# A change to a kernel

A Trainium2 kernel in raw Bass. Each change is traced through the code before it is run; then its result is given, and at the end why.

## The inputs

From the reference program:

~~~python
D_MODEL = 1024
BATCH = 1
SEQ = 256
DEPTH = 1
D_MIX = D_MODEL
D_MLSTM = D_MIX // 2
D_DIFF = D_MIX - D_MLSTM
ML_HEADS = 4
ML_HD = D_MLSTM // ML_HEADS
CONV_W = 4
CHUNK = 128
DA_HEADS = 4
DA_VD = D_DIFF // DA_HEADS
DA_QD = DA_VD // 2
Q_BLOCK = 128
REL_BUCKETS = 32
REL_MAX_DIST = 128
N_GROUPS = 4
EXP_PER_GROUP = 8
N_EXPERTS = N_GROUPS * EXP_PER_GROUP
TOP_K_FINE = 2
D_FF_EXP = 512
EPS = 1e-6
SUBLN_EPS = 1e-5
IN_COLS = 3 * D_MLSTM + 3 * D_DIFF
DEPTH_2 = 2
SSD_D_INNER = D_MODEL
SSD_HEADDIM = 64
SSD_HEADS = SSD_D_INNER // SSD_HEADDIM
SSD_GROUPS = 2
SSD_HPG = SSD_HEADS // SSD_GROUPS
SSD_STATE = 128
SSD_CONV = 4
SSD_CHUNK = 128
SSD_CONV_DIM = SSD_D_INNER + 2 * SSD_GROUPS * SSD_STATE
RET_HEADS = 4
RET_QK_DIM = 128
RET_HEAD_V = D_MODEL // RET_HEADS
RET_CHUNK = 128
ROPE_BASE = 10000.0
ATT_Q_HEADS = 16
ATT_KV_HEADS = 2
ATT_GROUP = ATT_Q_HEADS // ATT_KV_HEADS
ATT_HEAD_DIM = D_MODEL // ATT_Q_HEADS
WINDOW = 128
ATT_BLOCK = 128
N_BRANCH = 3
D_FF = 2816
def setup_inputs(seed=0):
    out = dict(first_inputs(seed))
    for name, value in second_inputs(seed + 1).items():
        if name != "x":
            out[name + "_2"] = value
    return out
def setup_inputs(seed=0):
    import zlib
    import numpy as np
    out = dict(_drawn_inputs(seed))
    spreads = {}
    factors = {'b_rg': 2.87, 'attn_sinks_2': 6.082}
    for name, (base, spread) in spreads.items():
        noise = np.random.default_rng([zlib.crc32(name.encode()), seed]).standard_normal(out[name].shape)
        drawn = base * np.exp(spread * noise) if base else spread * noise
        out[name] = __import__('jax').numpy.asarray(drawn.astype(out[name].dtype))
    for name, factor in factors.items():
        out[name] = (out[name] * factor).astype(out[name].dtype)
    return out
~~~

## The kernel

This version passes the check below. Parts that the changes do not touch are left out, as marked.

~~~python
from contextlib import ExitStack, contextmanager
import math
import concourse.bass as bass
import numpy as np
from concourse import mybir
P = 128
T = 256
TT = T // P
D = 1024
KT = D // P
UNIT = 2048
SLOTS = 6
BANKS = 8
# ... lines 14 to 27 left out
FF = 2816
FT = FF // P
# ... lines 30 to 34 left out
ATT_D = 64
# ... lines 36 to 41 left out
AHEAD_UNITS = 2
END_AHEAD = AHEAD_UNITS + 1
HI_BUFFERS = AHEAD_UNITS + 1
# ... lines 45 to 48 left out
WHOLE_UNITS = 2
# ... lines 50 to 52 left out
FIRST = [("g2", KT), ("convw", 16), ("convb", 4), ("mnorm", 4), ("mskip", 4), ("wgate", 12 * GATE_ROWS),
# ... lines 54 to 59 left out
    out, at = {}, 0
# ... lines 61 to 64 left out
def place(jobs, banks):
    where, uses = {}, [0] * banks
# ... lines 67 to 70 left out
        assert name not in where, name
        where[name] = (b, uses[b])
# ... lines 73 to 103 left out
    "pe": [("xturned", 4)]}
def ffn_in_jobs(f):
    return [f"{f}.in.{i}" for i in range(WHOLE_UNITS)] + [f"{f}.in.{i}.{n}" for i in range(WHOLE_UNITS, FT) for n in "ab"]
# ... lines 107 to 112 stand in the diff
              + [f"rq.{t}" for t in range(2)] + [f"rk.{t}" for t in range(2)]
              + [f"rv.{n}.{t}" for n in range(2) for t in range(2)]
              + [f"rg.{n}.{t}" for n in range(2) for t in range(2)]
# ... lines 116 to 122 left out
              + [f"as.0.{kv}.{i}" for i in range(2) for kv in range(2)] + ["g.0.1"]
              + [f"as.1.{kv}.{i}" for i in range(3) for kv in range(2)]
              + ["g.0.2"] + [f"as.1.{kv}.3" for kv in range(2)] + ["g.0.3"]
# ... lines 126 to 132 stand in the diff
assert len(LAYER_JOBS) % BANKS == 0
MIX_SPLIT = ([f"{r}.{i}" for r in ("rq", "rk") for i in range(2)]
             + [f"{r}.{n}.{i}" for r in ("rv", "rg") for n in range(2) for i in range(2)] + [f"xbc.{i}" for i in range(6)])
END_SPLIT = ([f"{a}.{b}.{i}" for b in (1, 2) for a in ("g", "b") for i in range(4)]
             + [f"mx.out.{n}.{i}" for n in range(2) for i in range(2)])
END_HOME = [(6, None, 4, 5)[j % 4] for j in range(14)] + [4, 3, 5, 6, None, 4]
END_READ = (["b.0.1", "b.0.2", "ap.1.1.1.1", "ap.1.1.1.1"] + END_SPLIT[:10]
            + ["g.2.2", "g.2.3", "g.2.3", "b.2.0", "b.2.1", "b.2.2"])
MID_SPLIT = (("z.0", "zT", "xbc.3"), ("z.1", "ro", "rkT.1"), ("z.2", "columns", "dt"), ("z.3", "xdt", "xbc.4"),
# ... lines 142 to 147 left out
SPLIT_BEFORE = {"f1": 0, "mx": FFN_SPLITS, "mid": FFN_SPLITS + len(MIX_SPLIT),
                "end": FFN_SPLITS + len(MIX_SPLIT) + len(MID_SPLIT),
                "f2": FFN_SPLITS + len(MIX_SPLIT) + len(MID_SPLIT) + len(END_SPLIT)}
SPLITS = SPLIT_BEFORE["f2"] + FFN_SPLITS
def row_units(name, jobs):
    return [(f"{name}.0", None), (f"{name}.1", jobs)]
def ffn_units(f):
    return ([(f"{f}.in.{i}", f"{f}.in.{i}" if i < WHOLE_UNITS else f"{f}.in.{i}.b") for i in range(FT)]
            + [(f"{f}.out.{i}", None if i < FT // 2 - 1 else f"{f}.out.1.1") for i in range(FT // 2)])
LAYER_UNITS = (ffn_units("f1") + row_units("rq", "rq.1") + row_units("rk", "rk.1")
# ... lines 158 to 164 stand in the diff
TWICE = 15
LAYER_SLOTS = [i % SLOTS if i < TWICE else 0 if i == TWICE else (i - 1) % SLOTS for i in range(len(LAYER_UNITS))]
FIRST_SLOTS = [i % SLOTS for i in range(len(FIRST_UNITS))]
class Banks:
    def __init__(self, full_sems, free_sems, jobs, base, l=None):
        self.full_sems, self.free_sems, self.base, self.l = full_sems, free_sems, base, l
        self.where, self.uses = place(jobs, BANKS)
    def bank(self, job):
        return self.where[job][0]
# ... lines 174 to 177 left out
    def full(self, job):
        return self.full_sems[self.bank(job)]
    def free(self, job):
        return self.free_sems[self.bank(job)]
    def filled(self, job):
        return self.full(job), self.count(job, 1)
    def drained(self, job):
        return self.free(job), self.count(job, 1)
    def claim(self, pe, job):
        b, use = self.where[job]
        if self.base[b] + use:
            pe.wait_ge(self.free(job), self.count(job, 0))
# ... lines 190 to 195 left out
    def __init__(self, landed_sems, parts_sem, units, slots, base, parts_base, B, l=None):
        self.landed_sems, self.parts_sem, self.base, self.B, self.l = landed_sems, parts_sem, base, B, l
# ... lines 198 to 200 left out
        self.index = {n: i for i, n in enumerate(self.names)}
        self.per = [slots.count(s) for s in range(SLOTS)]
        parts = [n for n in self.names if self.ends[n] is None]
# ... lines 204 to 229 left out
        self.make, self.prefix, self.per, self.l, self.before = make, prefix, per, l, before
# ... lines 231 to 238 left out
    def at(self, name, k=1):
        self.asked[name] = max(k, self.asked.get(name, 0))
        n = k + self.before.get(name, 0)
        assert n > 0, name
        return self.sem(name), (n if self.l is None else self.l * self.per.get(name, 1) + n)
# ... lines 244 to 253 left out
        self.where = {n: (engine, [i + 1 for i, other in enumerate(flat) if other == n])
                      for engine, flat in self.flat.items() for n in flat}
# ... lines 256 to 264 left out
    def at(self, name, k=1):
        engine, counts = self.where[name]
        return self.sems[engine], counts[k - 1]
# ... lines 268 to 282 left out
def split(ap, n):
    return ap.rearrange("p (n b) -> p n b", n=n)
class Memory:
    def __init__(self, area):
        self.area, self.at, self.high = area, 0, 0
    def take(self, n):
        ap = self.area[:, self.at:self.at + n]
        self.at += n
        self.high = max(self.high, self.at)
        return ap
def square_sums(act, x, scratch, sums, landed, flag):
    for t in range(TT):
        act.wait_ge(landed[t], 16)
        act.activation(scratch[:, t, :], x[:, t, :], ACT.Square, scale=D ** -0.5, accum_out=sums[:, t:t + 1]).then_inc(flag(), 1)
# ... lines 297 to 314 left out
        job, c, tokens = names[2 * t + odd], slice(4 * odd, 4 * odd + 4), slice(t * P, (t + 1) * P)
        eng.wait_ge(*B.filled(job))
        bank = split(ps[B.bank(job)][:], 4)
# ... lines 318 to 324 left out
    for job in names:
        pe.wait_ge(*B.drained(job))
def project_columns(pe, B, U, ps, ring, job, unit, moving, ready=None):
# ... lines 328 to 354 left out
    at = BLOCKS[block].index(u) * UNIT
    sp.dma_start(m.expert_slots[slot_of(u)], experts[quad, block, :, at:at + UNIT]).then_inc(landed[landing(u)], 16)
def load_units(sp, U, ring, source, ring_read=None, after_first=None, wait_too=None):
# ... lines 358 to 360 left out
        before = U.before(i)
# ... lines 362 to 369 left out
def first_scalar(act, step, m, ps, B, U, F):
# ... lines 371 to 383 left out
    def columns(name, i):
# ... lines 385 to 420 left out
        for st, lo, hi in ((0, 0, T), (1, T, T + P)):
# ... lines 422 to 438 left out
    def gate(i):
        job = f"z.{i}"
        act.wait_ge(*B.filled(job))
        act.activation(m.ez[:, 2 * i:2 * i + 2, :], split(ps[B.bank(job)][:], 2), ACT.Tanh, scale=0.5).then_inc(B.free(job), 1)
    def whole(c, scale):
# ... lines 444 to 479 left out
        job = f"n2.{i}"
        eng.wait_ge(*(F.at("xturned", i + 1) if t == 0 else B.filled(job)))
        dst, bank = m.hT[:, 2 * i:2 * i + 2, t * P:(t + 1) * P], half_of(ps, B, job, t)
        ins = copy(dst, bank, ACT.Copy) if odd else copy(dst, bank)
# ... lines 484 to 497 left out
def first_vector(dve, step, m, ps, B, U, F, M):
# ... lines 499 to 514 left out
    dve.tensor_tensor(m.xlo_first_r, m.xT, m.hT_r.bitcast(F32), ALU.subtract).then_inc(F["x_lo"], 1)
# ... lines 516 to 537 left out
    gate = ps[B.bank("gates")]
# ... lines 539 to 563 left out
        job = f"bc.{i}"
        dve.wait_ge(*B.filled(job))
        spread_and_mask(dve, split(ps[B.bank(job)][:], 2), m.me[:, 2 * i:2 * i + 2, :], m.c["mask"], B.free(job))
    scale = 64 ** -0.5
# ... lines 568 to 570 left out
        job = f"ds0.{c}"
# ... lines 572 to 613 left out
        job = f"num.{t}"
# ... lines 615 to 620 left out
        job = f"daT.{i}"
# ... lines 622 to 629 left out
        job = f"hT.{i}"
# ... lines 631 to 661 left out
        job = f"ydT.{i}"
# ... lines 663 to 691 left out
        ins = dve.scalar_tensor_tensor(out=out, in0=padded[:, j:j + T], scalar=w[:, j:j + 1], in1=out,
                                       op0=ALU.mult, op1=ALU.add)
# ... lines 694 to 698 left out
        ins = dve.scalar_tensor_tensor(out=out, in0=padded[:, j:j + T], scalar=w[:, j:j + 1], in1=out,
                                       op0=ALU.mult, op1=ALU.add)
# ... lines 701 to 703 left out
def spread_and_mask(dve, bank, out, mask, flag):
    both = mask.unsqueeze(1).to_broadcast([P, 2, P])
# ... lines 706 to 709 left out
    step(dve.tensor_reduce(stat, x, AX.X, ALU.add, negate=True))
    step(dve.tensor_scalar(stat, stat, 1.0 / width, None, ALU.mult))
    dve.tensor_tensor(x, x, bc(stat, list(x.shape)), ALU.add).then_inc(flag, 1)
def first_tensor(pe, m, ps, B, U, F):
    ident = m.c["ident"]
    ring = m.ring
# ... lines 716 to 745 left out
    for job in ("c.1", "v.0", "v.1", "qd.0"):
# ... lines 747 to 767 left out
        mm = pe.matmul(ps[B.bank("gates")][0:GATE_ROWS, 0:T], wgate[:, k, :], src[:, k % 4, :], start=k == 0, stop=k == 11)
# ... lines 769 to 813 left out
        job = f"num.{t}"
# ... lines 815 to 830 left out
        job = f"daT.{i}"
# ... lines 832 to 844 left out
        job = f"dout.{t}"
# ... lines 846 to 854 left out
    parts = first_unit("z.1", KT)
# ... lines 856 to 863 left out
        parts = first_unit(f"out.{n}.{u}", KT // 2)
# ... lines 865 to 912 left out
    bank = ps[B.bank(job)]
# ... lines 914 to 918 left out
        mm = pe.matmul(ps[B.bank(job)][:, k * T:(k + 1) * T], ident[0:n, first + k:first + k + 1].to_broadcast([n, P]),
                       rows[0:n, :], start=True, stop=True)
# ... lines 921 to 928 left out
    bank, chosen, before, ones = ps[B.bank("rank")], m.r.chosen, m.c["before"], m.c["ones"][:, 0:P]
# ... lines 930 to 945 left out
        ins = dve.scalar_tensor_tensor(out=r.lg[:, t, :], in0=ps[B.bank("route")][:, t * 36:(t + 1) * 36],
                                       scalar=m.ss[:, t:t + 1], in1=m.p["broute"], op0=ALU.mult, op1=ALU.add)
# ... lines 948 to 952 left out
    full = [P, TT, GROUPS, PER_GROUP]
# ... lines 954 to 959 left out
    step(dve.scalar_tensor_tensor(out=r.le, in0=r.hot1, scalar=NEG, in1=r.le, op0=ALU.mult, op1=ALU.add))
# ... lines 961 to 970 left out
    bank = ps[B.bank("rank")]
    step(dve.scalar_tensor_tensor(out=r.rank, in0=bank[:, 0:64].rearrange("p (t e) -> p t e", t=TT), scalar=1.0,
                                  in1=r.chosen, op0=ALU.add, op1=ALU.mult))
    dve.tensor_reduce(r.most, bank[:, 64:96], AX.X, ALU.max).then_inc(B.free("rank"), 1)
    step(dve.tensor_scalar(r.ranks[:, :, 0:EXPERTS], r.rank, m.c["first"][:, 0:1], None, ALU.subtract))
    moe_select(dve, m, m.sel, 0).then_inc(M["sel"], 1)
    for t in range(TT):
        ins = dve.tensor_tensor(r.ranks[:, t, EXPERTS:PASSES * EXPERTS].rearrange("p (q e) -> p q e", q=PASSES - 1),
                                r.rank[:, t, :].unsqueeze(1).to_broadcast([P, PASSES - 1, EXPERTS]),
                                bc(m.c["first"][:, 1:], [P, PASSES - 1, EXPERTS]), ALU.subtract)
    step(ins)
    dve.wait_ge(*B.drained("rank"))
    step(dve.tensor_tensor(r.over, bc(r.most, [P, PASSES]), m.c["first"], ALU.is_ge))
# ... lines 984 to 1001 left out
        ins = dve.tensor_copy(r.gates[:, t, EXPERTS:].rearrange("p (q e) -> p q e", q=PASSES - 1),
                              r.gates[:, t, 0:EXPERTS].unsqueeze(1).to_broadcast([P, PASSES - 1, EXPERTS]))
# ... lines 1004 to 1012 left out
assert sorted(u for block in BLOCKS for u in block) == list(range(LOADS))
# ... lines 1014 to 1034 left out
    at = turn * QUAD
# ... lines 1036 to 1038 left out
        ins = dve.tensor_tensor(o[:, t], m.c["slot"].rearrange("p (e s) -> p e s", e=QUAD),
                                bc(cols[:, t, :], [P, QUAD, CAP]), ALU.is_equal)
# ... lines 1041 to 1078 left out
def moe_scalar(act, m, ps, M):
    raise_ahead(act, M, "scalar")
    turns = act.value_load(m.r.turns_i[0:1, 0:1], min_val=QUADS, max_val=QUADS * PASSES)
    with act.Fori(0, turns) as i:
# ... lines 1083 to 1089 left out
        act.activation(m.hidT, ps[TURN][:], ACT.Copy).then_inc(M["hidT"], 1)
        for n in range(2):
            act.wait_ge(M["used"], (i + 1) * LOADS + DOWN_UNIT + 4 * (n + 1))
            act.activation(m.ym[:, n * 512:(n + 1) * 512], ps[DOWN + n][:], ACT.Copy).then_inc(M["rows"], 1)
# ... lines 1094 to 1102 left out
def moe_tensor(pe, m, ps, F, M, landed):
# ... lines 1104 to 1115 left out
    with pe.Fori(0, turns) as i:
        pe.wait_ge(M["hidden"], since(i))
        for first, bank in ((0, GATE), (UP_UNIT, UP)):
            for k in range(KT):
                if bank == GATE and k % 4 == 0:
                    pe.wait_ge(M["columns"], i * 2 + k // 4 + 1)
# ... lines 1122 to 1157 left out
def moe_loads(sp, m, B, U, F, M, landed, experts):
    sp.sem_inc(M["used"], LOADS)
    def load(u, quad):
        expert_load(sp, m, landed, experts, u, quad)
    def load_when_read(turn, units, quad):
# ... lines 1163 to 1165 left out
        else:
            sp.dma_start(m.expert_pairs[slot_of(units[0]) // 2], experts[quad, BLOCKS.index(units)]).then_inc(
# ... lines 1168 to 1184 left out
    sp.wait_ge(*B.filled("hT.1"))
# ... lines 1186 to 1216 left out
def unit_hi(act, m, U, F, names, j, his):
# ... lines 1218 to 1220 left out
    act.activation(his[j % len(his)], m.ring[U.slot(names[j])], ACT.Copy).then_inc(F["unit_hi"], 1)
def unit_lo(dve, m, U, F, f, names, j, his):
    slot = U.slot(names[j])
    dve.wait_ge(*F.at("unit_hi", SPLIT_BEFORE[f] + j + 1))
    dve.tensor_tensor(m.ring_r[slot], m.ring[slot], his[j % len(his)].bitcast(F32), ALU.subtract).then_inc(
        F["unit_lo"], 1)
def unit_parts(pe, m, U, F, f, names, j, his, k):
    pe.wait_ge(*F.at("unit_lo", SPLIT_BEFORE[f] + j + 1))
    return [v.rearrange("p (k n) -> p k n", k=k) for v in (his[j % len(his)], m.ring_r[U.slot(names[j])])]
def split_columns(pe, B, ps, job, parts, moving, ready=None):
    for c in range(2):
        mm = column_half(pe, B, ps, job, parts, moving, c, ready)
    mm.then_inc(B.full(job), 1)
def column_half(pe, B, ps, job, parts, moving, c, ready=None):
# ... lines 1235 to 1243 left out
def wide_columns(pe, B, ps, jobs, parts, both):
    for c, job in enumerate(jobs):
        B.claim(pe, job)
        bank = ps[B.bank(job)]
        hi, lo = [w[:, :, c * P:(c + 1) * P] for w in parts]
        pe.matmul(bank[:], hi[:, 0, :], both[:, 0, :], start=True, stop=False)
        for k in range(KT):
            pe.matmul(bank[:, 0:T], lo[:, k, :], both[:, k, 0:T], start=False, stop=False)
# ... lines 1252 to 1257 stand in the diff
    for c in range(2):
        if between and c == 1:
# ... lines 1260 to 1279 left out
        job = f"{f}.n.{i}"
# ... lines 1281 to 1290 left out
def ffn_tensor(pe, m, ps, B, U, F, f):
    units = ffn_unit_names(f)
    split_units = ffn_split_names(f)
    jobs = [f"{f}.in.{i}" for i in range(WHOLE_UNITS)]
# ... lines 1295 to 1300 left out
    whole_half(pe, B, U, ps, m, jobs[0], units[0], 1, [B.drained(f"{f}.n.{i}") for i in range(4)])
    whole_half(pe, B, U, ps, m, jobs[1], units[1], 1)
    pe.wait_ge(*F.at("x_lo", FFN_BEFORE[f] + TT))
    for i in range(WHOLE_UNITS, FT):
        parts = unit_parts(pe, m, U, F, f, split_units, i - WHOLE_UNITS, m.whi_r, KT)
        wide_columns(pe, B, ps, [f"{f}.in.{i}.{n}" for n in "ab"], parts, m.both_r)
    def out_matmuls(parts, kk, n, t):
        job = f"{f}.out.{n}.{t}"
# ... lines 1309 to 1317 left out
    for i in range(held_from):
        parts = unit_parts(pe, m, U, F, f, split_units, FT + i - WHOLE_UNITS, m.whi_r, 2)
        for kk in (2 * i, 2 * i + 1):
            pe.wait_ge(*F.at("ffn_hid", sofar(f, FT) + kk + 1))
# ... lines 1322 to 1326 left out
    pe.wait_ge(*F.at("ffn_hid", sofar(f, FT) + FT))
# ... lines 1328 to 1335 left out
def ffn_scalar(act, step, m, ps, B, U, F, f, gain, next_unit, next_columns, written=None):
# ... lines 1337 to 1340 left out
    for i in range(FT):
# ... lines 1342 to 1348 left out
        else:
            act.wait_ge(*F.at("ffn_hid", sofar(f, FT) + i - 1))
            for n, out in (("a", e), ("b", m.xn[:, i % 2, 0:T])):
                job = f"{f}.in.{i}.{n}"
                act.wait_ge(*B.filled(job))
                act.activation(out, ps[B.bank(job)][:, T:2 * T], ACT.Copy).then_inc(F["ffn_half"], 1)
# ... lines 1355 to 1365 left out
def ffn_columns_scalar(act, m, ps, B, F, f, gain, t):
    for i in (1, 3):
        job = f"{f}.n.{i}"
        act.wait_ge(*turned(B, F, f, i, t))
        bank = half_of(ps, B, job, t)
# ... lines 1371 to 1373 left out
        ins.then_inc(F["whole_act"] if t == 0 else B.free(job), 1)
def ffn_parts_scalar(act, m, B, F, f):
    for t in range(TT):
        tokens = slice(t * P, (t + 1) * P)
        if t == 0:
            act.wait_ge(*F.at("whole", FFN_BEFORE[f] + 2))
            act.wait_ge(*F.at("whole_act", FFN_BEFORE[f] + 2))
# ... lines 1381 to 1383 left out
        act.activation(m.both_r[:, :, tokens], m.hfull[:, :, tokens], ACT.Copy).then_inc(F["x_hi"], 1)
# ... lines 1385 to 1387 left out
def bridge_scalar(act, m, ps, B, F, f, next_columns, written=None):
    for n, t in OUT_ORDER:
        job = f"{f}.out.{n}.{t}"
        act.wait_ge(*B.filled(job))
        act.activation(m.xn[:, t, n * 512:(n + 1) * 512], ps[B.bank(job)][:], ACT.Square, scale=D ** -0.5,
                       accum_out=m.halves[:, n, t:t + 1]).then_inc(F[f"{f}.pss"], 1)
# ... lines 1394 to 1399 left out
def ffn_vector(dve, step, m, ps, B, U, F, f, gain, post, next_unit, next_columns, post_landed=None, written=None):
# ... lines 1401 to 1404 left out
    for i in range(FT):
# ... lines 1406 to 1408 left out
        if i < WHOLE_UNITS:
            job = f"{f}.in.{i}"
            dve.wait_ge(*F.at("ffn_silu", sofar(f, FT) + i + 1))
            dve.tensor_tensor(e, e, ps[B.bank(job)][:, T:2 * T], ALU.mult).then_inc(B.free(job), 1)
            dve.wait_ge(*B.drained(job))
        else:
            u = m.xn[:, i % 2, 0:T]
            for k, (n, out) in enumerate((("a", e), ("b", u))):
                job = f"{f}.in.{i}.{n}"
                dve.wait_ge(*F.at("ffn_half", sofar(f, 2 * (FT - WHOLE_UNITS)) + 2 * (i - WHOLE_UNITS) + k + 1))
# ... lines 1419 to 1434 left out
        job, c = f"{f}.n.{i}", slice(2 * i, 2 * i + 2)
# ... lines 1436 to 1445 left out
def bridge_vector(dve, m, ps, B, F, f, post, weight, next_columns, written=None):
# ... lines 1447 to 1450 left out
        job = f"{f}.out.{n}.{t}"
# ... lines 1452 to 1473 left out
def bridge_pool(pool, step, m, F, f, last=False):
# ... lines 1475 to 1495 left out
def mix_tensor(pe, m, ps, B, U, F):
    ident, ring = m.c["ident"], m.ring
    moving = [x.rearrange("p t k n -> p k t n") for x in (m.mh_r, m.mhlo_r)]
    def high_rows_ahead(job, parts, t, held, hi_ready, lo_ready):
        bank, hi, lo = ps[B.bank(job)][:], held[0], held[1]
# ... lines 1501 to 1510 left out
    def part_rows(job, parts, u, t, held, ready=None, between=None):
# ... lines 1512 to 1523 left out
    def split_rows(jobs, f, units, j, his, held, ready=None):
# ... lines 1525 to 1645 left out
    def ssd_out(i):
# ... lines 1647 to 1649 left out
        for c in range(2):
            for s in range(2):
                for e in range(2):
                    h = 4 * i + 2 * c + e
                    lo, n = (0, T) if s == 0 else (P, P)
# ... lines 1655 to 1658 left out
    pe.wait_ge(*F.at("cs_copies", 3))
# ... lines 1660 to 1708 left out
    def branch(b):
# ... lines 1710 to 1721 left out
        pe.wait_ge(*F.at("end_lo", b))
        for i in range(4):
# ... lines 1724 to 1729 stand in the diff
    def attend(t):
        pe.wait_ge(*F.at("ap", t + 1))
# ... lines 1732 to 1762 left out
def mid_unit_scalar(act, m, B, U, F, j):
# ... lines 1764 to 1766 left out
    act.activation(m.mid_r[j], m.ring[U.slot(name)], ACT.Copy).then_inc(F["unit_hi"], 1)
def mix_columns_scalar(act, m, ps, B, F, t):
    for i in range(4):
# ... lines 1770 to 1774 left out
        ins.then_inc(F["mx.hi"], 1)
def mix_scalar(act, step, m, ps, B, U, F, next_unit, next_columns):
# ... lines 1777 to 1782 left out
    act.activation(m.wdt_r[0], lp["wdt"], ACT.Copy).then_inc(F["wdt_hi"], 1)
    for j in range(NEXT_UNITS["f1"], 6):
        unit(j)
    for n in range(2):
        for t in range(TT):
# ... lines 1788 to 1792 left out
            act.activation(m.rv[:, t, n * 512:(n + 1) * 512], ps[B.bank(job)][:], ACT.Copy).then_inc(B.free(job), 1)
# ... lines 1794 to 1801 left out
    for i in range(6):
# ... lines 1803 to 1807 left out
        act.activation(m.xpad[:, 2 * i:2 * i + 2, 3:], split(ps[B.bank(job)][:], 2), ACT.Copy).then_inc(B.free(job), 1)
# ... lines 1809 to 1811 left out
        for n in (2 * i, 2 * i + 1):
            ins = act.activation(m.xc[:, n, :], m.xpad[:, n, 0:T], ACT.Identity, bias=lp["convb"][:, n:n + 1],
                                 scale=lp["convw"][:, 4 * n:4 * n + 1])
        ins.then_inc(F["tap"], 1)
    for name, n in (("rqT", 0), ("rkT", 1)):
        for i in range(2):
            job = f"{name}.{i}"
            act.wait_ge(*B.filled(job))
            act.activation(m.rT[:, n, 2 * i:2 * i + 2, :], split(ps[B.bank(job)][:], 2),
                           ACT.Copy).then_inc(B.free(job), 1)
    mid(1)
    for lo, hi in CONV_PARTS:
        act.wait_ge(*F.at("conv", hi))
        act.activation(m.xc[:, lo:hi, :], m.xc[:, lo:hi, :], ACT.Silu).then_inc(F["xc"], 1)
# ... lines 1826 to 1829 left out
    act.activation(m.drow[2][0:16, :], m.drow[2][0:16, :], ACT.Ln, bias=1.0).then_inc(F["dt_ln"], 1)
# ... lines 1831 to 1837 left out
    for g in range(SSD_G):
        job = f"cb.{g}"
        act.wait_ge(*B.filled(job))
        act.activation(m.cb[:, g, :], ps[B.bank(job)][:, 0:3 * P], ACT.Copy).then_inc(B.free(job), 1)
# ... lines 1842 to 1853 left out
    act.activation(m.omean, m.ov, ACT.Copy, scale=-1.0 / T).then_inc(F["o_mean"], 1)
# ... lines 1855 to 1860 left out
    def decay(i):
        act.wait_ge(*B.drained(f"sbc.{i}"))
        for k in range(2):
            h = 2 * i + k
            for s, lo, hi in ((0, 0, T), (1, T, T + P)):
                e = m.sw[:, h % 8, lo:hi]
                act.activation(e, e, ACT.Exp, bias=m.dcol[:, 32 + s * 16 + h:33 + s * 16 + h]).then_inc(F["decay"], 1)
    def queries(i):
        job = f"aq.{i}"
        act.wait_ge(*B.filled(job))
        act.activation(m.aq[:, 2 * i:2 * i + 2, :], split(ps[B.bank(job)][:], 2), ACT.Copy,
                       scale=ATT_D ** -0.5).then_inc(B.free(job), 1)
# ... lines 1873 to 1888 left out
    act.activation(m.akv, ps[B.bank("akv")][:], ACT.Copy).then_inc(B.free("akv"), 1)
    mid(9)
    for i in range(6, 8):
        decay(i)
    queries(3)
# ... lines 1894 to 1899 stand in the diff
        elif b == 2:
            act.wait_ge(*F.at("ysum", i + 1))
        for k in range(2):
            n = b * KT + 2 * i + k
            ins = act.activation(gates_of(m, i)[:, k, :], ps[B.bank(job)][:, k * T:(k + 1) * T], ACT.Tanh,
                                 bias=m.hbg[:, n:n + 1], scale=0.5)
        ins.then_inc(B.free(job), 1)
    gate(0, 0)
    mid(11)
    for i in range(4):
        job = f"rT.{i}"
        act.wait_ge(*B.filled(job))
        for k in range(2):
            n = 2 * i + k
            ins = act.activation(m.yret[:, n, :], ps[B.bank(job)][:, k * T:(k + 1) * T], ACT.Copy,
                                 scale=lp["gret"][:, n:n + 1])
        ins.then_inc(B.free(job), 1)
    act.wait_ge(*B.filled("avT"))
    act.activation(m.akv[:, T:2 * T], ps[B.bank("avT")][:, 0:T], ACT.Copy).then_inc(B.free("avT"), 1)
    act.wait_ge(*F.at("ssd_gated", 4))
    act.activation(m.ysum, m.zT, ACT.Square).then_inc(F["ssd_squares"], 1)
# ... lines 1921 to 1937 left out
    gate(0, 2)
    mid(14)
    mid(15)
    gate(0, 3)
# ... lines 1942 to 1944 left out
    step(act.activation(m.srs, m.srs, ACT.Ln))
    act.activation(m.srs, m.srs, ACT.Exp, scale=-0.5).then_inc(F["ssd_rs"], 1)
# ... lines 1947 to 1955 stand in the diff
        if t == 1:
            gate(1, 0)
        for kv in range(2):
            for j in range(2):
                for s in range(t + 1):
# ... lines 1961 to 1981 stand in the diff
def gates_of(m, i):
    at = 2 * ((i + 2) % 4)
    return m.sg[:, at:at + 2, :]
def turned_probs(eng, m, ps, B, F, t, kv, j, s):
    job = f"ap.0.{kv}.{j}" if t == 0 else f"ap.1.{kv}.{j}.{s}"
    eng.wait_ge(*B.filled(job))
    if t:
        for k in range(2):
            eng.wait_ge(*B.filled(f"ao.0.{k}"))
    n = (kv * 2 + j) * (t + 1) + s
    dst = m.pT[:, n * 512:(n + 1) * 512]
    if (j + s) % 2:
        eng.activation(dst, ps[B.bank(job)][:], ACT.Copy).then_inc(B.free(job), 1)
# ... lines 1995 to 1999 left out
def mix_columns_vector(dve, step, m, ps, B, F, t):
    for i in range(4):
        job = f"mx.n.{i}"
        dve.wait_ge(*F.at("mx.hi", 4 * t + i + 1))
# ... lines 2004 to 2009 left out
def mix_vector(dve, step, m, ps, B, U, F, next_unit, next_columns):
# ... lines 2011 to 2064 left out
    for at in (32, 64, 96):
        dve.tensor_copy(cs[at:at + 16, :], cs[0:16, :]).then_inc(F["cs_copies"], 1)
# ... lines 2067 to 2138 left out
    def feature_sums():
# ... lines 2140 to 2142 left out
        dve.tensor_tensor(m.srs, m.ysum[:, 0, :], m.ysum[:, 1, :], ALU.add).then_inc(F["ssd_sq"], 1)
# ... lines 2144 to 2183 left out
    def probabilities(t):
# ... lines 2185 to 2187 left out
        step(dve.tensor_tensor(m.asum[:, c], m.asum[:, c], m.asink[:, c], ALU.add))
        step(dve.reciprocal(m.asum[:, c], m.asum[:, c]))
        for h in range(0, ATT_H, 8):
# ... lines 2191 to 2201 stand in the diff
            step(dve.scalar_tensor_tensor(out=s, in0=s, scalar=1.0, in1=m.srs.unsqueeze(1).to_broadcast([P, 2, T]),
                                          op0=ALU.add, op1=ALU.mult))
            dve.tensor_tensor(y, bank, s, ALU.mult).then_inc(B.free(job), 1)
            dve.wait_ge(*B.drained(job))
        else:
            dve.scalar_tensor_tensor(out=s, in0=s, scalar=1.0, in1=bank, op0=ALU.add, op1=ALU.mult).then_inc(B.free(job), 1)
            dve.wait_ge(*B.drained(job))
            dve.tensor_tensor(y, y, s, ALU.add).then_inc(F["ysum"], 1)
    def end_unit(j):
        if j < len(END_SPLIT):
            unit_lo(dve, m, U, F, "end", END_SPLIT, j, m.ehi_r)
    def low(n, out, whole, hi):
        dve.wait_ge(*F.at("end_hi", n))
        dve.tensor_tensor(out, whole, hi.bitcast(F32), ALU.subtract).then_inc(F["end_lo"], 1)
# ... lines 2216 to 2225 left out
    for t in range(TT):
# ... lines 2227 to 2231 left out
        if t == 1:
            end_unit(2)
        for j in range(2):
            job = f"ao.{t}.{j}"
            dve.wait_ge(*B.filled(job))
            dve.tensor_copy(m.yatt[:, 4 * j:4 * j + 4, t * P:(t + 1) * P],
                            split(ps[B.bank(job)][:], 4)).then_inc(B.free(job), 1)
    for b in (1, 2):
        u = (b - 1) * 8 + END_AHEAD
        for i in range(4):
# ... lines 2242 to 2247 stand in the diff
            end_unit(u + (4 if b == 1 else 5) + i)
            branch(b, i)
            if b == 2:
                c = slice(2 * i, 2 * i + 2)
                dve.wait_ge(*F.at("ysum", 4 + i + 1))
                dve.tensor_scalar(m.yhi_r[0][:, c, :], m.ysum[:, c, :], 0.5, None, ALU.mult).then_inc(F["sum_hi"], 1)
                dve.wait_ge(*F.at("sum_hi", i + 1))
                dve.scalar_tensor_tensor(out=m.sumlo_r[:, c, :], in0=m.ysum[:, c, :], scalar=0.5,
# ... lines 2256 to 2262 left out
LAYER_PER.update({
             "rope": 4, "conv": CONV_T, "xc": 2, "dt_rows": 2, "decay": 32,
# ... lines 2265 to 2274 stand in the diff
    m.half = sb("minus_half", [P, 8], F32)[:]
    m.ss = sb("sums", [P, TT], F32)[:]
    m.pr = sb("post_roots", [P, TT], F32)[:]
    m.halves = split(sb("half_sums", [P, 2 * TT], F32)[:], 2)
# ... lines 2279 to 2282 left out
    layer, n_layer = offsets(LAYER)
    kept = n_second
# ... lines 2285 to 2300 stand in the diff
    S = Memory(area)
    S.at = total - kept
    m.second_area = S.take(n_second)
# ... lines 2304 to 2306 left out
    m.post, m.post2 = S.take(2 * D), S.take(D)
    early_scores = tail[:, S.at - 2 * D:S.at]
    m.layer_area = S.take(n_layer)
    m.lp = {k: m.layer_area[:, o:o + w] for k, (o, w) in layer.items()}
    W = Memory(area)
    first, n_first = offsets(FIRST)
# ... lines 2313 to 2364 left out
    halves = [[split(slot[:, i * 1024:(i + 1) * 1024], 4) for i in range(2)] for slot in area_slots]
# ... lines 2366 to 2386 left out
    R = Memory(area_r)
    shared_r = [R.take(UNIT) for _ in range(HI_BUFFERS)]
    m.hid_r, m.hidlo_r, m.both_r = split(R.take(FT * T), FT), split(R.take(FT * T), FT), split(R.take(KT * 2 * T), KT)
    m.whi_r = [shared_r[0], shared_r[1], hT_r, shared_r[2]]
    W.at = R.at
    m.fe = [W.take(T) for _ in range(2)]
    m.hfull = split(W.take(KT * T), KT)
    assert W.at <= extra_at
    W = Memory(area)
    R = Memory(area_r)
    R.at = HI_BUFFERS * UNIT
    m.mhi_r = [shared_r[2], extra_r, shared_r[0], shared_r[1]]
    m.mhlo_r = R.take(KT * T).rearrange("p (t k n) -> p t k n", t=TT, k=KT)
    m.sumlo_r = split(area_r[:, 2 * UNIT:3 * UNIT], KT)
    m.ylo_r = [split(area_r[:, i * UNIT:(i + 1) * UNIT], KT) for i in (0, 1)]
    m.ehi_r = [hT_r if i is None else area_r[:, i * UNIT:(i + 1) * UNIT] for i in END_HOME]
    rt, zT, xdt, _ = [W.take(KT * T) for _ in range(4)]
    al = W.take(ATT_H * 2 * P)
    m.rope = al[:, 0:2048].rearrange("p (n t c) -> p n t c", n=2, t=TT)
# ... lines 2406 to 2414 left out
    m.wdt_r = [area_r[:, W.at + 1024 + i * P:W.at + 1024 + (i + 1) * P] for i in range(2)]
    rw = W.take(RET_H * 3 * P)
    m.rw, m.akv = split(rw, RET_H), rw[:, 0:512]
    conv = W.take(CONV_T * (T + 3) + CONV_T * T)
    m.xpad = split(conv[:, 0:CONV_T * (T + 3)], CONV_T)
    m.sw = split(conv[:, 0:8 * 3 * P], 8)
    m.xc = split(conv[:, CONV_T * (T + 3):], CONV_T)
# ... lines 2422 to 2427 stand in the diff
    m.mid_r = [homes[home] for _, home, _ in MID_SPLIT]
    m.sg = m.xc[:, 4:12, :]
    m.zT = split(zT, KT)
    m.xdt, m.ysum = split(xdt, TT), split(xdt, KT)
    turned = W.take(KT * T)
    m.yatt = split(turned, KT)
# ... lines 2434 to 2442 left out
def build(nc, x, const, first, second, layer, post, post2, normf, w_first, w_experts, w_layers, out):
    with ExitStack() as ctx:
# ... lines 2445 to 2449 left out
        def both(dt):
            with ExitStack() as own:
                yield lambda name, n: own.enter_context(nc.sbuf_tensor(name, [P, n], dt))[:]
        m = lay_out(sb, both)
        ps = [ctx.enter_context(nc.psum_tensor(f"bank{b}", [P, 512], F32)) for b in range(BANKS)]
        full = [sem(f"bank{b}_full") for b in range(BANKS)]
        free = [sem(f"bank{b}_read") for b in range(BANKS)]
        landed = [sem(f"slot{s}_landed") for s in range(SLOTS)]
# ... lines 2458 to 2461 left out
        M = {n: sem(f"moe_{n}") for n in ("sel", "selg", "gathered", "columns", "used", "gate_silu", "dve_step", "hidden",
# ... lines 2463 to 2482 left out
        def _(sp):
# ... lines 2484 to 2489 left out
            load_units(sp, U1, m.ring, lambda i: w_first[i],
                       after_first={2: lambda: sp.dma_start(m.first_area, first).then_inc(F.sem("params"), 16),
# ... lines 2492 to 2494 left out
            sp.sem_inc(F.sem("const_in"), 1)
# ... lines 2496 to 2502 left out
            for i, (t, lo, hi) in enumerate(PIECES):
                sp.wait_ge(*written.at("out", i + 1))
                sp.dma_start(out[0, t * P:(t + 1) * P, lo:hi], m.x[:, t, lo:hi]).then_inc(F.sem("out_written"), 16)
            sp.wait_ge(F.sem("out_written"), len(PIECES) * 16)
        @block.gpsimd
        def _(pool):
            first = Chain(pool, steps["pool"])
# ... lines 2510 to 2539 left out
        def _(act):
            first = Chain(act, steps["act"])
# ... lines 2542 to 2577 left out
        def _(dve):
            first = Chain(dve, steps["dve"])
# ... lines 2580 to 2671 left out
def kernel(**inputs):
# ... lines 2673 to 2714 left out
    for l in range(LAYERS):
# ... lines 2716 to 2724 left out
        z, xbc, rq, rk, rv, rg, aq, akv, gate = (w[:, i:j] for i, j in (
# ... lines 2726 to 2730 left out
        pairs = []
# ... lines 2732 to 2762 left out
~~~

## The check

Each version is built for the chip and then run in the instruction-level simulator with its race detector on. The run must end, and the outputs must be finite and agree with the reference within bounds. A version can fail by a data race, a semaphore race, a deadlock, NaN or inf, wrong values, a read of memory that it has not written, or a refusal by the build. The simulator fills memory that was never written with NaN and refuses most reads of bytes that still belong to an earlier tile.

## Change 1, to the kernel above

~~~diff
--- before.py
+++ after.py
@@ -107,6 +107,13 @@
 SKIPPED = range(4, 18, 2)
 def with_skips(jobs):
     return [n for job in jobs for n in ([None, job] if job in [f"f1.in.{i}.a" for i in SKIPPED] else [job])]
+WIDE = ([(1, 2), (1, 3)] + [(2, i) for i in range(4)], [(1, i) for i in range(4)] + [(2, i) for i in range(3)])
+def is_wide(name, b, i):
+    return (b, i) in WIDE["gb".index(name)]
+def end_jobs(name, b, i):
+    return [f"{name}.{b}.{i}.{n}" for n in "ab"] if is_wide(name, b, i) else [f"{name}.{b}.{i}"]
+def fillers(n):
+    return [None] * (-n % BANKS)
 LAYER_JOBS = ([f"f1.n.{i}" for i in range(4)] + with_skips(ffn_in_jobs("f1"))
               + [f"f1.out.{n}.{t}" for n in range(2) for t in range(2)]
               + [f"mx.n.{i}" for i in range(4)]
@@ -126,7 +133,8 @@
               + ["b.0.0", "ssum"] + [f"b.0.{i}" for i in range(1, 4)]
               + [f"ap.0.{kv}.{j}" for kv in range(2) for j in range(2)] + ["g.1.0", "ao.0.0", "ao.0.1"]
               + [f"ap.1.{kv}.{j}.{s}" for kv in range(2) for j in range(2) for s in range(2)] + ["g.1.1", "ao.1.0", "ao.1.1"]
-              + [f"{a}.{m}.{i}" for m in (1, 2) for a in ("g", "b") for i in range(4) if (a, m, i // 2) != ("g", 1, 0)]
+              + [job for m in (1, 2) for a in ("g", "b") for i in range(4) if (a, m, i // 2) != ("g", 1, 0)
+                 for job in end_jobs(a, m, i)] + fillers(len(WIDE[0]) + len(WIDE[1]))
               + [f"mx.out.{n}.{t}" for n in range(2) for t in range(2)]
               + [f"f2.n.{i}" for i in range(4)] + ffn_in_jobs("f2")
               + [f"f2.out.{n}.{t}" for n in range(2) for t in range(2)])
@@ -158,7 +166,7 @@
                + [u for r in ("rv", "rg") for n in range(2) for u in row_units(f"{r}.{n}", f"{r}.{n}.1")]
                + [(f"xbc.{i}", f"xbc.{i}") for i in range(6)] + [(f"z.{i}", f"z.{i}") for i in range(4)]
                + [(f"aq.{i}", f"aq.{i}") for i in range(3)] + [("akv", "akv"), ("aq.3", "aq.3")]
-               + [(f"{a}.{m}.{i}", f"{a}.{m}.{i}") for m in range(3) for a in ("g", "b") for i in range(4)]
+               + [(f"{a}.{m}.{i}", end_jobs(a, m, i)[-1]) for m in range(3) for a in ("g", "b") for i in range(4)]
                + [u for n in range(2) for u in row_units(f"mx.out.{n}", f"mx.out.{n}.1")]
                + ffn_units("f2"))
 LAYER_PARTS = sum(end is None for _, end in LAYER_UNITS)
@@ -1252,6 +1260,21 @@
         for k in range(1, KT):
             mm = pe.matmul(bank[:], hi[:, k, :], both[:, k, :], start=False, stop=k == KT - 1)
         mm.then_inc(B.full(job), 1)
+def wide_end(pe, B, ps, jobs, parts, both, first):
+    for c, job in enumerate(jobs):
+        B.claim(pe, job)
+        bank = ps[B.bank(job)][:]
+        hi, lo = [w[:, :, c * P:(c + 1) * P] for w in parts]
+        if len(both[0].shape) == 4:
+            halves = bank.rearrange("p (h t n) -> p h t n", h=2, t=TT)
+        else:
+            halves = split(bank, 2)
+        pe.matmul(halves, hi[:, 0, :], both[0], start=True, stop=False)
+        for k in range(KT):
+            pe.matmul(halves[:, first], lo[:, k, :], both[k][:, first], start=False, stop=False)
+        for k in range(1, KT):
+            mm = pe.matmul(halves, hi[:, k, :], both[k], start=False, stop=k == KT - 1)
+        mm.then_inc(B.full(job), 1)
 def whole_half(pe, B, U, ps, m, job, unit, t, ready=None, between=None):
     pe.wait_ge(*U.landed(unit))
     w = m.ring[U.slot(unit)].rearrange("p (k n) -> p k n", k=KT)
@@ -1724,6 +1747,13 @@
             end_columns("b", b, i, (m.yhi_r[b - 1], m.ylo_r[b - 1]))
     def end_columns(name, b, i, held):
         job = f"{name}.{b}.{i}"
+        if is_wide(name, b, i):
+            parts = unit_parts(pe, m, U, F, "end", END_SPLIT, END_SPLIT.index(job), m.ehi_r, KT)
+            if name == "g":
+                wide_end(pe, B, ps, end_jobs(name, b, i), parts, m.mboth_r, 0)
+            else:
+                wide_end(pe, B, ps, end_jobs(name, b, i), parts, m.yboth_r[b - 1], 1)
+            return
         B.claim(pe, job)
         parts = unit_parts(pe, m, U, F, "end", END_SPLIT, END_SPLIT.index(job), m.ehi_r, KT)
         split_columns(pe, B, ps, job, parts, held)
@@ -1894,6 +1924,14 @@
     mid(10)
     def gate(b, i):
         job = f"g.{b}.{i}"
+        if is_wide("g", b, i):
+            for k in range(2):
+                n = b * KT + 2 * i + k
+                z = gates_of(m, i)[:, k, :]
+                act.wait_ge(*F.at("gate_sum", 2 * WIDE[0].index((b, i)) + k + 1))
+                ins = act.activation(z, z, ACT.Tanh, bias=m.hbg[:, n:n + 1], scale=0.5)
+            ins.then_inc(F["wide_gate"], 1)
+            return
         act.wait_ge(*B.filled(job))
         if b == 1:
             act.wait_ge(*B.drained(f"b.0.{i}"))
@@ -1947,9 +1985,19 @@
     def end_unit(j):
         if j >= len(END_SPLIT):
             return
-        act.wait_ge(*B.filled(END_READ[j]))
+        act.wait_ge(*B.filled(END_READ[j] + ".b" if END_READ[j] + ".b" in B.where else END_READ[j]))
         act.wait_ge(*U.landed(END_SPLIT[j]))
         act.activation(m.ehi_r[j], m.ring[U.slot(END_SPLIT[j])], ACT.Copy).then_inc(F["unit_hi"], 1)
+    def halves(name, b, i):
+        if name == "b":
+            out = m.yatt[:, 2 * i:2 * i + 2, :]
+            act.wait_ge(*(F.at("end_lo", 2) if b == 1 else F.at("ysum", i + 1)))
+        else:
+            out = gates_of(m, i)
+            act.wait_ge(*(B.drained(f"b.0.{i}") if b == 1 else F.at("ysum", i + 1)))
+        for c, job in enumerate(end_jobs(name, b, i)):
+            act.wait_ge(*B.filled(job))
+            act.activation(out[:, c, :], ps[B.bank(job)][:, T:2 * T], ACT.Copy).then_inc(F[f"{name}_half"], 1)
     end_unit(0)
     end_unit(1)
     for t in range(TT):
@@ -1961,21 +2009,33 @@
                     if (j + s) % 2:
                         turned_probs(act, m, ps, B, F, t, kv, j, s)
     end_unit(2)
-    for b in (1, 2):
-        u = (b - 1) * 8 + END_AHEAD
-        for i in range(4):
-            end_unit(u + i)
-            if b == 1 and i < 2:
-                for k in range(2):
-                    act.wait_ge(*B.filled(f"ao.1.{k}"))
-                    act.wait_ge(*B.drained(f"ao.1.{k}"))
-                act.activation(m.yhi_r[i], (m.yret, m.yatt)[i], ACT.Copy).then_inc(F["end_hi"], 1)
-            if (b, i) != (1, 0):
-                gate(b, i)
-        for i in range(4, 8):
-            end_unit(u + i)
-    for j in range(16 + END_AHEAD, len(END_SPLIT)):
-        end_unit(j)
+    for i in range(2):
+        end_unit(3 + i)
+        for k in range(2):
+            act.wait_ge(*B.filled(f"ao.1.{k}"))
+            act.wait_ge(*B.drained(f"ao.1.{k}"))
+        act.activation(m.yhi_r[i], (m.yret, m.yatt)[i], ACT.Copy).then_inc(F["end_hi"], 1)
+    gate(1, 1)
+    end_unit(5)
+    halves("g", 1, 2)
+    end_unit(6)
+    halves("g", 1, 3)
+    gate(1, 2)
+    end_unit(7)
+    gate(1, 3)
+    for i in range(4):
+        halves("b", 1, i)
+        end_unit(8 + i)
+    for i in range(4):
+        halves("g", 2, i)
+        if i:
+            gate(2, i - 1)
+        end_unit(12 + i)
+    gate(2, 3)
+    end_unit(16)
+    for i in range(3):
+        halves("b", 2, i)
+        end_unit(17 + i)
     bridge_scalar(act, m, ps, B, F, "mx", next_columns)
     for j in range(NEXT_UNITS["mx"]):
         next_unit(j)
@@ -2191,11 +2251,31 @@
             ins = dve.tensor_tensor(m.al[t][:, h:h + 8, :], m.al[t][:, h:h + 8, :],
                                     bc(m.asum[:, t * 16 + h:t * 16 + h + 8], [P, 8, (t + 1) * P]), ALU.mult)
         ins.then_inc(F["ap"], 1)
+    def halves_sum(name, b, i, out):
+        first = 2 * WIDE["gb".index(name)].index((b, i))
+        for c, job in enumerate(end_jobs(name, b, i)):
+            dve.wait_ge(*F.at(f"{name}_half", first + c + 1))
+            dve.tensor_tensor(out[:, c, :], out[:, c, :], ps[B.bank(job)][:, 0:T], ALU.add).then_inc(B.free(job), 1)
+            dve.wait_ge(*B.drained(job))
+            if name == "g":
+                dve.sem_inc(F["gate_sum"], 1)
+    def gate_sum(b, i):
+        if is_wide("g", b, i):
+            halves_sum("g", b, i, gates_of(m, i))
     def branch(b, i):
         job = f"b.{b}.{i}"
-        dve.wait_ge(*B.drained(f"g.{b}.{i}"))
+        s, y = gates_of(m, i), m.ysum[:, 2 * i:2 * i + 2, :]
+        if is_wide("b", b, i):
+            halves_sum("b", b, i, m.yatt[:, 2 * i:2 * i + 2, :])
+        if is_wide("g", b, i):
+            dve.wait_ge(*F.at("wide_gate", WIDE[0].index((b, i)) + 1))
+        else:
+            dve.wait_ge(*B.drained(f"g.{b}.{i}"))
+        if is_wide("b", b, i):
+            step(dve.scalar_tensor_tensor(out=s, in0=s, scalar=1.0, in1=m.yatt[:, 2 * i:2 * i + 2, :], op0=ALU.add, op1=ALU.mult))
+            dve.tensor_tensor(y, y, s, ALU.add).then_inc(F["ysum"], 1)
+            return
         dve.wait_ge(*B.filled(job))
-        s, y = gates_of(m, i), m.ysum[:, 2 * i:2 * i + 2, :]
         bank = split(ps[B.bank(job)][:], 2)
         if b == 0:
             dve.wait_ge(*F.at("ssd_rs"))
@@ -2242,6 +2322,7 @@
             end_unit(u + i)
             if b == 1 and i < 2:
                 low(1 + i, m.ylo_r[i], (m.yret, m.yatt)[i], m.yhi_r[i])
+            gate_sum(b, i)
         if b == 2:
             end_unit(u + 4)
         for i in range(4):
@@ -2265,10 +2346,10 @@
              "sw": 8, "ssd_gated": 4,
              "a_max": 2, "a_sink": 2, "a_sink_exp": 2, "a_exp": 32, "ap": 2, "ysum": 8})
 LAYER_PER.update({"unit_hi": SPLITS, "unit_lo": SPLITS, "mx.hi": 8, "mx.cols": 4, "turned": 12,
-                  "whole": 4, "whole_act": 4, "x_hi": 4, "x_lo": 4, "end_hi": 2, "end_lo": 2, "cs_copies": 3,
+                  "whole": 4, "whole_act": 4, "x_hi": 4, "x_lo": 4, "gate_sum": 2 * len(WIDE[0]), "wide_gate": len(WIDE[0]), "g_half": 2 * len(WIDE[0]), "b_half": 2 * len(WIDE[1]), "end_hi": 2, "end_lo": 2, "cs_copies": 3,
                   "sum_hi": 4, "sum_lo": 4, "tap": 6, "ssd_hi": 4, "ssd_lo": 4, "ffn_hid": 2 * FT, "ffn_silu": 2 * FT, "ffn_half": 4 * (FT - WHOLE_UNITS)})
 LAYER_BEFORE = {f"f2.{n}": 2 for n in ("pss", "prstd", "x", "ss", "rstd", "xn")}
-DVE_STEPS, ACT_STEPS, POOL_STEPS = 121, 3, 19
+DVE_STEPS, ACT_STEPS, POOL_STEPS = 128, 3, 19
 def lay_out(sb, both):
     m = type("Views", (), {})()
     m.x = sb("x", [P, TT, D], F32)[:]
@@ -2285,16 +2366,23 @@
     total, n_tail = 33064, 4704
     m.turns = sb("turns", [P, 1], I32)[:]
     with both(F32) as sb_f32:
+        hT, ring = sb_f32("columns", KT * T), sb_f32("ring", SLOTS * UNIT)
         m.xn = split(sb_f32("rows", TT * D), TT)
-        hT, ring, area = sb_f32("columns", KT * T), sb_f32("ring", SLOTS * UNIT), sb_f32("work", total)
+        area = sb_f32("work", total)
         tail = sb_f32("tail", n_tail)
     with both(F32R) as sb_f32r:
-        rows_r = sb_f32r("rows_parts", TT * D)
-        hT_r, ring_r, area_r = (sb_f32r("columns_parts", KT * T), sb_f32r("ring_parts", SLOTS * UNIT),
-                                sb_f32r("work_parts", 2 * FT * T + 2 * KT * T + HI_BUFFERS * UNIT))
+        hT_r, ring_r, rows_r, area_r = (sb_f32r("columns_parts", KT * T), sb_f32r("ring_parts", SLOTS * UNIT),
+                                        sb_f32r("rows_parts", TT * D),
+                                        sb_f32r("work_parts", 2 * FT * T + 2 * KT * T + HI_BUFFERS * UNIT))
         extra_at = total - kept - UNIT
         sb_f32r("between_parts", extra_at - 2 * FT * T - 2 * KT * T - HI_BUFFERS * UNIT)
         extra_r = sb_f32r("extra_parts", UNIT)
+    with both(F32R) as sb_f32r:
+        sb_f32r("ahead_parts", KT * T + SLOTS * UNIT)
+        pair_r = sb_f32r("pair_parts", TT * D + HI_BUFFERS * UNIT + KT * T)
+    rows_apart = (TT * D + HI_BUFFERS * UNIT) // (KT * T)
+    pairs = pair_r.rearrange("p (h t k n) -> p k h t n", t=TT, k=KT, n=P)
+    m.mboth_r = [pairs[:, k, ::rows_apart] for k in range(KT)]
     m.mh_r = rows_r.rearrange("p (t k n) -> p t k n", t=TT, k=KT)
     m.hT, m.hrows, m.hT_r = split(hT, KT), split(hT, TT), split(hT_r, KT)
     m.ring, m.ring_r = ([v[:, s * UNIT:(s + 1) * UNIT] for s in range(SLOTS)] for v in (ring, ring_r))
@@ -2422,6 +2510,10 @@
     m.pT = conv[:, 0:4096]
     turned_at = W.at - CONV_T * (2 * T + 3)
     m.yhi_r = [split(area_r[:, turned_at + i * UNIT:turned_at + (i + 1) * UNIT], KT) for i in range(2)]
+    assert turned_at % T == 0
+    m.yboth_r = [area_r[:, i * UNIT:i * UNIT + turned_at + UNIT].rearrange("p (h n) -> p h n", n=T) for i in range(2)]
+    apart = turned_at // T
+    m.yboth_r = [[v[:, k:k + apart + 1:apart] for k in range(KT)] for v in m.yboth_r]
     homes = {"rT": area_r[:, 0:UNIT], "xdt": area_r[:, 2 * UNIT:3 * UNIT], "ro": area_r[:, 4 * UNIT:5 * UNIT],
              "rg": area_r[:, 5 * UNIT:6 * UNIT], "aq": area_r[:, 6 * UNIT:7 * UNIT],
              "sw": area_r[:, turned_at:turned_at + UNIT], "columns": hT_r, "zT": area_r[:, UNIT:2 * UNIT]}
~~~

### Trace

1. The hunks, in order.
 - `WIDE`, `is_wide`, `end_jobs`, `fillers`: names for split PSUM jobs, six for `g` and seven for `b`.
 - `LAYER_JOBS`: each wide end job becomes `.a`/`.b`, and fillers follow.
 - `LAYER_UNITS`: the ring release job becomes the last half.
 - `wide_end`: a new PE routine over 512 columns. `end_columns` dispatches to it with `m.mboth_r` or `m.yboth_r`.
 - ACT: wide `gate`, new `halves`, `end_unit` reading `.b`, and the loop written out by hand.
 - DVE: `halves_sum`, `gate_sum`, and a wide path in `branch`.
 - Semaphores `gate_sum`, `wide_gate`, `g_half`, `b_half`; `DVE_STEPS` goes from 121 to 128.
 - `lay_out`: `rows` moves behind `ring`, a second `both(F32R)` scope makes `ahead_parts` and `pair_parts`, and `yboth_r` appears.

2. Job counts. `WIDE[0]` has 2+4=6 entries and `WIDE[1]` 4+3=7, so 13 jobs are added. `-13 % 8` is 3 fillers, 16 in all, so `assert len(LAYER_JOBS) % BANKS == 0` still holds. `None` entries already occur through `with_skips`. From `mx.out` on, bank positions are as before. The body of `place` is left out.

3. Arithmetic in `wide_end`. For `b`, `yboth_r[i][k]` takes rows k and k+apart of a view that starts at `i*UNIT`. These are `area_r` columns `i*UNIT+k*256` (`ylo_r`) and `turned_at+i*UNIT+k*256` (`yhi_r`). With `first`=1 the bank halves hold hi·lo and hi·hi+lo·hi. For `g`, `first`=0 puts the weights' low part on `mh_r`. The sum of halves is the right product both ways. `start=True` falls only on the first matmul, which covers all 512 columns, so the later low-part matmuls accumulate where bits are set, as the Trainium skill's PSUM page describes. One output is 2 KiB, one bank.

4. Does `turned_at % T == 0` hold? Four takes of 2048, `al` 4096 and `rw` 1536 are printed; lines 2406 to 2414 are left out. Home `aq` at `area_r[6*UNIT:7*UNIT]` must end by 14336, which suggests 14336+1536=15872=62·256. No printed line contradicts the assert.

5. ACT against DVE in a bank. ACT reads `[:, T:2*T]` and increments `g_half` or `b_half`; DVE waits `first + c + 1` before reading `[:, 0:T]`, and only DVE increments `B.free(job)`. For (1,2) the counts are 1, 2; for (2,0), 5, 6; for (2,3), 11, 12. The `b` counts run from 1 to 14. ACT issues halves in the same order as `WIDE`. The bank is never read by both engines at once.

6. Are the scratch tiles free? `halves("b",1,i)` waits `end_lo` 2, after DVE's read of `yatt` in `low`. For b=2 it waits `ysum` i+1, after the b=1 multiply that read `yatt`. For `gates_of`, b=1 waits `drained("b.0.i")` and b=2 waits `ysum`. DVE's read-modify-write of `y` at b=2 follows `wide_gate`, which follows ACT's `ysum` wait. In `halves_sum`, `drained(job)` closes the same-engine read-after-write that the Trainium skill's VectorE page warns about. Each holds.

7. Deadlock trial, first trips. ACT runs hi5, halves g.1.2, hi6, halves g.1.3, gate(1,2), hi7, gate(1,3). DVE runs lo5, sum(1,2), lo6, sum(1,3), lo7, branch(1,0). gate(1,2) needs `gate_sum` 1 and 2, after lo5, and hi5 is already issued; hi6 needs g.1.2.b filled, which needs lo2 only. No cycle.

8. Middle and last trips. Under round-robin placement g.2.0.a claims the bank of b.1.0.a, drained in branch(1,0), which needs halves b.1.0; ACT issues that before halves g.2.0. gate(2,0) needs sum(2,0) after lo11, and hi11 precedes it. hi14 waits g.2.2.b; DVE's lo14 precedes sum(2,3), whose halves come after hi14. gate(2,3) then hi16; DVE needs lo15 and lo16 before branch(2,0), both available. halves b.2.0 claims against g.2.0.a, drained by sum(2,0). hi19 waits b.2.2.b, and lo19 precedes branch(2,3), which waits `wide_gate` 6. It ends.

9. Weight homes. hi15 goes to home 3, which is `mhlo_r`; `END_READ[15]` is g.2.3, now `.b`, the last reader. hi10 takes home 4 after b.1.2.b, hi14 after g.2.2.b. Ring releases also use the last half. Closed. `DVE_STEPS`: the wide `b` path adds one `step` seven times, 121+7=128.

10. Address of `mboth_r`. `pair_parts` has 2048+6144+2048=10240 columns, h=5, `rows_apart`=4. h=0 lies on `rows_parts`. h=4 starts at 8192, which is `work_parts` column 6144 = `HI_BUFFERS*UNIT`, exactly `mhlo_r`. `ahead_parts` skips 2048+12288, the widths of `columns_parts` and `ring_parts`. The bytes coincide, provided allocation restarts at the same place when each `both` scope closes, as the existing F32/F32R pairs already need.

11. Who writes those bytes under the name `pair_parts`? High parts go to `m.mh_r`, a view of `rows_parts`; low parts go to `m.mhlo_r`, a view of `area_r`, that is `work_parts`. `pair_r` is used only for `pairs` and `m.mboth_r`, and `m.mboth_r` is passed only as a matmul operand. No printed line writes through `pair_parts`. The surrounding code keeps to the writer's name: `hi.bitcast(F32)` in `low`, `his[...].bitcast(F32)` in `unit_lo`, `m.hT_r.bitcast(F32)`, although F32 tensors lie over the same bytes. `yboth_r` also keeps to `area_r`.

12. Consequence. The check refuses most reads of bytes that still belong to an earlier tile. At g.1.2.a, the first wide `g` job, `pe.matmul(halves, hi[:, 0, :], both[0], ...)` reads `pair_parts`, whose bytes were last written as `rows_parts` and `work_parts`. This read happens on every schedule. The physical values would be correct, so only the ownership rule is at stake. The Trainium skill does not say how two overlapping names are tracked.

13. Weighing. Counts, order, banks and arithmetic close. The sole standing fault is the read through a name that nothing writes, met at g.1.2.a. The forecast is a refused read of another tile's bytes; if overlapping names are tracked only by address, the version would pass, with the same `mboth_r` read as its riskiest access.

Verdict before the run: it reads memory that it has not written, or goes out of bounds (chance of passing: 37 in 100).

### Result

The version read memory that it had not written, or went out of bounds.

~~~text
RuntimeError: Attempt to read data for sbuf tensor pair_parts (id: 25) accessed memory that's potentially conflicting with
  - rows_parts (line 2544, 
~~~

## Trying a fix

Steps 11 and 12 found this: `pair_parts`, the tensor the message says was read, is never written; `rows_parts` and `work_parts` own the conflicting bytes. One written F32R tensor must span both, with `rows_r` and `area_r` as its slices and `m.mboth_r` its view.

~~~diff
--- before.py
+++ after.py
@@ -2372,15 +2372,12 @@
         tail = sb_f32("tail", n_tail)
     with both(F32R) as sb_f32r:
-        hT_r, ring_r, rows_r, area_r = (sb_f32r("columns_parts", KT * T), sb_f32r("ring_parts", SLOTS * UNIT),
-                                        sb_f32r("rows_parts", TT * D),
-                                        sb_f32r("work_parts", 2 * FT * T + 2 * KT * T + HI_BUFFERS * UNIT))
+        hT_r, ring_r, pair_r = (sb_f32r("columns_parts", KT * T), sb_f32r("ring_parts", SLOTS * UNIT),
+                                sb_f32r("pair_parts", TT * D + 2 * FT * T + 2 * KT * T + HI_BUFFERS * UNIT))
+        rows_r, area_r = pair_r[:, 0:TT * D], pair_r[:, TT * D:]
         extra_at = total - kept - UNIT
         sb_f32r("between_parts", extra_at - 2 * FT * T - 2 * KT * T - HI_BUFFERS * UNIT)
         extra_r = sb_f32r("extra_parts", UNIT)
-    with both(F32R) as sb_f32r:
-        sb_f32r("ahead_parts", KT * T + SLOTS * UNIT)
-        pair_r = sb_f32r("pair_parts", TT * D + HI_BUFFERS * UNIT + KT * T)
     rows_apart = (TT * D + HI_BUFFERS * UNIT) // (KT * T)
-    pairs = pair_r.rearrange("p (h t k n) -> p k h t n", t=TT, k=KT, n=P)
+    pairs = pair_r[:, 0:TT * D + HI_BUFFERS * UNIT + KT * T].rearrange("p (h t k n) -> p k h t n", t=TT, k=KT, n=P)
     m.mboth_r = [pairs[:, k, ::rows_apart] for k in range(KT)]
     m.mh_r = rows_r.rearrange("p (t k n) -> p t k n", t=TT, k=KT)
~~~

Writers of `m.mh_r` and `m.mhlo_r` and the wide matmuls now share one tensor. Its 2048+21504 columns replace the two adjacent allocations, so addresses and total space stay the same, and the first 10240 columns keep `rows_apart` at 4. The main risk is a check that treats the stepped view as one span, since F32 data such as `m.ysum` lies in its gap. A hidden race or order fault weighs less. Chance of passing: 77 in 100.

The patched version was refused by the build.

~~~text
DOES NOT COMPILE: (TensorTensor: I-3444)Source Kernel "kernel:"File "kernel.py",line 523 [INTERNAL_ERROR] [NCC_IBIR228] State buffer allocation failed: total size of tensors that need to be allocated in state buffer to execute I-3444 exceeds state buffer per-partition capacity.
Total accessed bytes per partition: 234664
Tensor details:
work: 132256 Bytes per Partition and total of: 16928768 Bytes in SB
columns_parts: 8192 Bytes per Partition and total of: 1048576 Bytes in SB
pair_parts: 94208 Bytes per Partition and total of: 12058624 Bytes in SB
SB partition size: 229376
[cut]
~~~

### A second try, on top of the first

The run shows the first cause untested, since nothing was simulated, and the patch short: its merged tensor does not fit beside the others. The build adds the full sizes of the tensors that I-3444 touches: `work` 132256, `columns_parts` 8192 and `pair_parts` 94208 bytes, 234656 against 229376, and it reports 234664. The last is (2048+21504)*4. With `work_parts` in place of `pair_parts`, 21504*4=86016, the sum would be 226464 and would fit. `yboth_r` and `both_r` need most of `work_parts` in one piece, so the rows cannot join it. The repair can read high and low parts through their own tensors. Each `g` half then becomes its own accumulation group, the first finished before the second starts, since `start=True` clears the written-bits of the whole bank. Job names, drains and the 512-column `b` path stay.

~~~diff
--- before.py
+++ after.py
@@ -1266,8 +1266,5 @@
         bank = ps[B.bank(job)][:]
         hi, lo = [w[:, :, c * P:(c + 1) * P] for w in parts]
-        if len(both[0].shape) == 4:
-            halves = bank.rearrange("p (h t n) -> p h t n", h=2, t=TT)
-        else:
-            halves = split(bank, 2)
+        halves = split(bank, 2)
         pe.matmul(halves, hi[:, 0, :], both[0], start=True, stop=False)
         for k in range(KT):
@@ -1275,4 +1272,14 @@
         for k in range(1, KT):
             mm = pe.matmul(halves, hi[:, k, :], both[k], start=False, stop=k == KT - 1)
+        mm.then_inc(B.full(job), 1)
+def apart_end(pe, B, ps, jobs, parts, pair):
+    for c, job in enumerate(jobs):
+        B.claim(pe, job)
+        halves = ps[B.bank(job)][:].rearrange("p (h t n) -> p h t n", h=2, t=TT)
+        hi, lo = [w[:, :, c * P:(c + 1) * P] for w in parts]
+        for h, weights in enumerate(((hi, lo), (hi,))):
+            terms = [(w, k) for w in weights for k in range(KT)]
+            for j, (w, k) in enumerate(terms):
+                mm = pe.matmul(halves[:, h], w[:, k, :], pair[h][:, k], start=j == 0, stop=j == len(terms) - 1)
         mm.then_inc(B.full(job), 1)
 def whole_half(pe, B, U, ps, m, job, unit, t, ready=None, between=None):
@@ -1751,5 +1758,6 @@
             parts = unit_parts(pe, m, U, F, "end", END_SPLIT, END_SPLIT.index(job), m.ehi_r, KT)
             if name == "g":
-                wide_end(pe, B, ps, end_jobs(name, b, i), parts, m.mboth_r, 0)
+                pair = [x.rearrange("p t k n -> p k t n") for x in (m.mh_r, m.mhlo_r)]
+                apart_end(pe, B, ps, end_jobs(name, b, i), parts, pair)
             else:
                 wide_end(pe, B, ps, end_jobs(name, b, i), parts, m.yboth_r[b - 1], 1)
@@ -2372,13 +2380,10 @@
         tail = sb_f32("tail", n_tail)
     with both(F32R) as sb_f32r:
-        hT_r, ring_r, pair_r = (sb_f32r("columns_parts", KT * T), sb_f32r("ring_parts", SLOTS * UNIT),
-                                sb_f32r("pair_parts", TT * D + 2 * FT * T + 2 * KT * T + HI_BUFFERS * UNIT))
-        rows_r, area_r = pair_r[:, 0:TT * D], pair_r[:, TT * D:]
+        hT_r, ring_r, rows_r, area_r = (sb_f32r("columns_parts", KT * T), sb_f32r("ring_parts", SLOTS * UNIT),
+                                        sb_f32r("rows_parts", TT * D),
+                                        sb_f32r("work_parts", 2 * FT * T + 2 * KT * T + HI_BUFFERS * UNIT))
         extra_at = total - kept - UNIT
         sb_f32r("between_parts", extra_at - 2 * FT * T - 2 * KT * T - HI_BUFFERS * UNIT)
         extra_r = sb_f32r("extra_parts", UNIT)
-    rows_apart = (TT * D + HI_BUFFERS * UNIT) // (KT * T)
-    pairs = pair_r[:, 0:TT * D + HI_BUFFERS * UNIT + KT * T].rearrange("p (h t k n) -> p k h t n", t=TT, k=KT, n=P)
-    m.mboth_r = [pairs[:, k, ::rows_apart] for k in range(KT)]
     m.mh_r = rows_r.rearrange("p (t k n) -> p t k n", t=TT, k=KT)
     m.hT, m.hrows, m.hT_r = split(hT, KT), split(hT, TT), split(hT_r, KT)
~~~

The tensor sizes return to those that built before, and no tensor is left that is read but never written. Half 0 receives high and low weights times the high part, half 1 the high weights times the low part, so the sum is unchanged. The last matmul alone raises the full count. The remaining risks are an order or lifetime fault in the `b` path, which neither run has shown clean, and the ownership check on `yboth_r`. Chance of passing: 80 in 100.

The patched version passed the check.

The run confirms the repair; no chip ran it. It cures the fault but gives up the shared 512-column stream of the six wide `g` jobs. Cause 1's "must span both, with `rows_r` and `area_r` as its slices" is false: the patch that passed has no tensor over both and reads each part through its writer's tensor. Cause 2's "so the rows cannot join it" is not shown: `both_r` takes 4096 of 21504 columns, and `yboth_r`'s span rests on `turned_at`, which depends on left-out lines.

## Why change 1 failed

The deciding rule comes from the first message and the check's description: most reads through one SBUF tensor's name are refused where the bytes conflict with another overlapping tensor's data. Before the change each part was written and read through one tensor, `m.mh_r` through `rows_r` and `m.mhlo_r` through `area_r`.

The Trainium skill's SBUF page makes an operand a start address with steps, so the matmul would read the intended bytes: only the checker objects. A chip was not run.

The trace in hindsight. The forecast was right, for the right cause. Steps 10 and 11 decided it, and both hold. The result settles step 12's doubt: overlapping names are tracked by tensor, not by address alone. The patched version keeps the job counts, banks and waits of steps 2 to 9, though not the matmul sequence of step 3 for `g`; the simulator met no fault there. No run confirms g.1.2.a as the first read. Step 4's 15872 remains a guess over left-out lines, and the passing build shows only that the assert holds.

To carry over. When a change adds a second SBUF tensor over existing bytes so that one operand spans two old buffers, check that the writers of the data it reads were moved to the new tensor's name, or read each part through the tensor that its writer uses.
